# A change to a kernel

A Trainium2 kernel in raw Bass. Each change is traced through the code before it is run; then its result is given, and at the end why.

## The inputs

From the reference program:

~~~python
D_MODEL = 1024
BATCH = 1
SEQ = 512
DEPTH = 1
GRID_W = 64
CTX_LEN = 256
RET_HEADS = 4
RET_DK = 128
RET_DV = 128
RET_CHUNK = 128
WIN_HEADS = 8
WIN_KV_HEADS = 2
WIN_HEAD_DIM = 64
WINDOW = 128
WIN_BLOCK = 128
NA_HEADS = 8
NA_HEAD_DIM = 64
NA_ROWS_MAX = 8
NA_COLS = 16
N_EXPERTS = 16
EXPERT_HIDDEN = 1024
CAPACITY_FACTOR = 2
N_BRANCHES = 3
N_MOD = 6
ROPE_BASE = 10000.0
EPS = 1e-6
NEG_INF = -1e30
RET_QK = RET_HEADS * RET_DK
RET_V = RET_HEADS * RET_DV
WIN_Q = WIN_HEADS * WIN_HEAD_DIM
WIN_KV = WIN_KV_HEADS * WIN_HEAD_DIM
NA_W = NA_HEADS * NA_HEAD_DIM
IN_SPLITS = (('q_r', RET_QK), ('k_r', RET_QK), ('v_r', RET_V), ('g_r', RET_V),
             ('q_w', WIN_Q), ('k_w', WIN_KV), ('v_w', WIN_KV),
             ('q_n', NA_W), ('k_n', NA_W), ('v_n', NA_W),
             ('gates', N_BRANCHES * D_MODEL))
IN_COLS = 2 * RET_QK + 2 * RET_V + WIN_Q + 2 * WIN_KV + 3 * NA_W + N_BRANCHES * D_MODEL
KV_NAMES = ('k_r', 'v_r', 'k_w', 'v_w', 'k_n', 'v_n')
def setup_inputs(seed=0):
    out = dict(first_inputs(seed))
    for name, value in second_inputs(seed + 1).items():
        if name != "x":
            out[name + "_2"] = value
    return out
def setup_inputs(seed=0):
    import zlib
    import numpy as np
    out = dict(_drawn_inputs(seed))
    spreads = {}
    factors = {'b_mod': 2.985,
     'g_mix': 7.649,
     'g_ffn': 7.759,
     'ret_gn': 8.0,
     'win_sink': 8.0,
     'na_rpb': 8.0,
     'mla_q_norm_2': 8.0,
     'mla_kv_norm_2': 6.026,
     'gla_af_b_2': 5.416,
     'gla_ab_b_2': 5.725,
     'pool_scale_2': 4.481,
     'gla_af_w2_2': 3.973,
     'gla_ab_w2_2': 3.941,
     'gla_norm_2': 4.794}
    for name, (base, spread) in spreads.items():
        noise = np.random.default_rng([zlib.crc32(name.encode()), seed]).standard_normal(out[name].shape)
        drawn = base * np.exp(spread * noise) if base else spread * noise
        out[name] = jnp.asarray(drawn.astype(out[name].dtype))
    for name, factor in factors.items():
        out[name] = (out[name] * factor).astype(out[name].dtype)
    return out
~~~

## The kernel

This version passes the check below. Parts that the changes do not touch are left out, as marked.

~~~python
import concourse.bass as bass
from concourse import mybir
from contextlib import ExitStack
import numpy as np
P = 128
D = 1024
KT = D // P
CTX, SEQ = 256, 512
TOK = CTX + SEQ
TT = TOK // P
EPS = 1e-6
NE, CAP, FF = 16, 64, 1024
# ... lines 13 to 30 left out
def window_q_cols(t):
    return np.r_[t * 64:t * 64 + 64, (t + 4) * 64:(t + 4) * 64 + 64]
def stream_plan():
    def cols(w, lead, name, c0, n):
        return [((name, t), w, lead, None, np.arange(c0 + t * P, c0 + t * P + P)) for t in range(n)]
    def rhs(w, lead, name, c0, n, per=2):
        return [((name, i), w, lead, np.arange(i * per * P, (i + 1) * per * P), np.arange(c0, c0 + n))
                for i in range(KT // per)]
    out = []
    def mod1(b):
# ... lines 41 to 47 stand in the diff
        out += mod1(b)
    out += [(("q_w", t), "w_in", (0,), None, B1["q_w"] + window_q_cols(t)) for t in range(4)]
    out += cols("w_in", (0,), "k_w", B1["k_w"], 1) + cols("w_in", (0,), "v_w", B1["v_w"], 1)
    out += mod2(0, 0)
    out += rhs("w_in", (0,), "v_n", B1["v_n"], 512)
    out += cols("w_in", (0,), "q_n", B1["q_n"], 4) + cols("w_in", (0,), "k_n", B1["k_n"], 4)
    out += mod2(0, 1)
    win_rows = np.concatenate([window_q_cols(t) for t in range(4)])
    for f in range(0, KT, 2):
        for b, w, rows in ((0, "w_ret", None), (1, "w_win", win_rows), (2, "w_na", None)):
# ... lines 58 to 109 left out
def is_modulation(name):
    kind = name[0] if isinstance(name[0], tuple) else (name[0],)
    return kind[0] == "mod1" or kind[0] in (("mod2", 0), ("mod2", 1))
# ... lines 113 to 115 left out
PARAMS = (("bmod", 96), ("gmix", 16), ("gffn", 8), ("gfinal", 8), ("cond", 16), ("cond2", 16),
# ... lines 117 to 125 left out
CONST = (("ident", 128), ("ones", 128), ("rot_r", 128), ("rot_w", 128), ("rot_m", 128),
# ... lines 127 to 132 left out
DW = 1408
ARENA = 53184 - 2 * KT * TOK - NSLOT * UNIT - 4096 - NPAR - NCONST - 520
def constants():
# ... lines 136 to 139 left out
    put("ones", 1.0)
# ... lines 141 to 168 left out
    cm, sm = np.ones((P, SEQ), f), np.zeros((P, SEQ), f)
# ... lines 170 to 176 left out
    return {
        "consts": c,
        "t_ret": np.concatenate([*tables(128), u], 1).astype(f),
# ... lines 180 to 185 left out
FILLERS = 13
# ... lines 187 to 212 left out
def program(nc, dram, scratch, out):
# ... lines 214 to 231 left out
    with ExitStack() as ctx:
        def sbuf(name, cols):
            return ctx.enter_context(nc.sbuf_tensor(name, [P, cols], f32))
        with nc.sbuf_tensor("residual", [P, KT * TOK], f32) as R, nc.sbuf_tensor("hidden", [P, KT * TOK], f32) as H:
            R3, H3 = (a[:, :].rearrange("p (k t) -> p k t", k=KT) for a in (R, H))
# ... lines 237 to 259 left out
        def sem(name):
            if name not in sems:
                sems[name] = ctx.enter_context(nc.semaphore(name))
            return sems[name]
# ... lines 264 to 280 left out
        def C(name, n=None):
            a, b = CCOL[name]
            return con[:, a:b]
# ... lines 284 to 302 left out
        modA = split(small[:, 0:96], a=48)
        gmA = split(small[:, 96:112], a=KT)
        gmF = small[:, 112:120]
        cond = split(small[:, 120:136], a=KT)
# ... lines 307 to 332 left out
        class Eng:
# ... lines 334 to 336 left out
            def at(self, value, key):
                return value if self.it is None else self.it * self.per.get(key, 0) + value
            def next(self, name, n=1):
                self.seen[name] = self.seen.get(name, 0) + n
                return sem(name), self.at(self.seen[name], name)
            def upto(self, name, total):
                self.seen[name] = max(total, self.seen.get(name, 0))
                return sem(name), self.at(total, name)
            def sig(self, name, n=1):
                self.made[name] = self.made.get(name, 0) + n
                self.last = (sem(name), self.made[name], name)
                return sem(name), n
# ... lines 349 to 357 left out
            def taken(self, *name):
                g = group_no[name]
                return psum_free[g % 3], self.at(g // 3 + 1, "slot")
            def begin(self, it, per):
                self.it, self.per, self.start = it, per, (dict(self.seen), dict(self.made))
            def end(self, turns):
                seen, made = self.start
                for k, v in list(self.seen.items()):
                    d = v - seen.get(k, 0)
                    assert d == self.per.get(k, 0), (self.name, k, d)
                    self.seen[k] = v + (turns - 1) * d
                for k, v in list(self.made.items()):
                    self.made[k] = v + (turns - 1) * (v - made.get(k, 0))
# ... lines 371 to 373 left out
        RET = 6144
# ... lines 375 to 377 left out
        rTab = area(RET + 10240, 1024 + DW)
        rCos, rSin, rDist = rTab[:, 0:512], rTab[:, 512:1024], rTab[:, 1024:1024 + DW]
# ... lines 380 to 430 left out
        modRow = {("mod1", b): area(D * b if b < 2 else RET + 19200, D) for b in range(6)}
# ... lines 432 to 438 left out
        rSqs = split(area(12288, KT * TOK), a=KT)
# ... lines 440 to 511 left out
        def _(pe):
            E = Eng(pe, "pe")
            state = dict(g=0, tile=0, owed=0, ended=0, token=0)
            def group(*name):
                g = state["g"]
                group_no[name] = g
                state["g"] += 1
                if g >= 3:
                    pe.wait_ge(psum_free[g % 3], E.at(g // 3, "slot"))
                return psum[:, (g % 3) * 1024:(g % 3) * 1024 + 1024]
            def mm(o, lhsT, rhs, start, stop):
                return nc.tensor.matmul(o, lhsT, rhs, start=start, stop=stop)
            def flip(o, a):
                return nc.tensor.transpose(o, a, C("ident")[0:a.shape[0], 0:a.shape[0]])
            def refill(ins):
                if state["owed"]:
                    ins.then_inc(sem("weights_used"), state["owed"])
                    state["owed"] = 0
            def weights(*name):
                n = state["tile"]
                assert plan[n] == name, (plan[n], name)
                state["tile"] += 1
# ... lines 534 to 537 left out
            def done(n=1):
                for _ in range(n):
                    state["ended"] += 1
                    if state["ended"] % 2 == 0:
                        state["owed"] += 1
            def project(name, w, src, nk, chunks, M=P, src0=0):
                ps = group(*name)
# ... lines 545 to 553 left out
            def weight_parts(*name):
                weights(*name)
                i = len(split_reader)
                assert split_tiles[i] == state["tile"] - 1
                pe.wait_ge(sem("tile_split"), i + 1)
                return parts[:, i % 2, 0, :], parts[:, i % 2, 1, :]
            def project_tile(tile, name, chunks, first=False, src=(Hhi, Hlo), ready="hidden_ready"):
                hi, lo = weight_parts(*tile)
                ps = group(*name)
# ... lines 563 to 572 left out
                split_reader.append((psum_full, state["g"]))
                done()
            def project_tokens(tiles, name):
                ps = [group(*name, p) for p in range(TT // 2)]
                for i, tile in enumerate(tiles):
# ... lines 578 to 584 left out
                                         k == 0 and n == 0, k == KT - 1 and n == 2)
                                if j == 0 and t == 0 and n == 0:
                                    refill(ins)
                            if k == KT - 1 and t % 2:
                                ins.then_inc(psum_full, 1)
                    if i < len(tiles) - 1:
                        ins.then_inc(sem("token_tile_used"), 1)
                        state["token"] += 1
                        split_reader.append((sem("token_tile_used"), state["token"]))
# ... lines 594 to 604 stand in the diff
                                 k == 0, k == KT - 1)
                        if g == 0:
                            refill(ins)
                    done()
                ins.then_inc(psum_full, 1)
            def modulation_turn(name, b, free=True):
                pe.wait_ge(*E.taken(name, "row", b))
                ps = group(name, "column", b)
                for f in range(KT):
                    ins = flip(ps[:, 2 * f:2 * f + 2], modRow[name, b][0:2, f * P:(f + 1) * P])
                    if free:
                        refill(ins)
                ins.then_inc(psum_full, 1)
            def token_sums(name, srcs, tiles):
                ps = group("stat", name)
                for i, src in enumerate(srcs):
                    for t in tiles:
                        at = i * TT + t
                        ins = mm(ps[:, at:at + 1], src[:, t * P:(t + 1) * P], C("ones")[:, 0:1], True, True)
                ins.then_inc(psum_full, 1)
            def add_up(ps, k, src, tiles, weight, first=True):
                for i, t in enumerate(tiles):
                    n = weight.shape[1]
                    ins = mm(ps[:, i * n:(i + 1) * n], src[:, k, t * P:(t + 1) * P], weight,
                             k == 0 and i == 0, k == KT - 1 and i == len(tiles) - 1)
                if k == KT - 1:
                    ins.then_inc(psum_full, 1)
            def spread(name, col, tiles):
                ps = group("rstd", name)
                for t in tiles:
                    ins = mm(ps[:, t * P:(t + 1) * P], rstd[:, col + t:col + t + 1].to_broadcast([P, P]),
                             C("ident"), True, True)
                ins.then_inc(psum_full, 1)
            def statistics(name, tiles):
                pe.wait_ge(*E.next("squares_added", KT - 1))
                token_sums(name, [nRs], tiles)
                pe.wait_ge(*E.next("rstd_ready"))
                spread(name, 0, tiles)
            def rotations(name, rot, src, tiles, M=P):
                for t in tiles:
                    ps = group("rot", *name, t)
                    ins = mm(ps[0:M, 0:SEQ], rot[0:M, 0:M], src(t), True, True)
                    ins.then_inc(psum_full, 1)
            def attention(name, score, value, pw):
# ... lines 649 to 651 left out
                def scores(i):
                    ps = group("S", name, i)
# ... lines 654 to 657 left out
                def turn(i):
                    pe.wait_ge(*E.taken("S", name, i))
                    ps = group("T", name, i)
# ... lines 661 to 681 left out
                def inverse_sums(t):
                    pe.wait_ge(*E.next("rinv_ready"))
                    ps = group("R", name, t)
                    for qi in range(nq):
                        for hh in range(2):
                            col = (t % 2) * 8 + qi * 2 + hh
                            ins = mm(ps[64 * hh:64 * hh + 64, qi * P:(qi + 1) * P],
                                     rinv[:, col:col + 1].to_broadcast([P, 64]), C("ident"), True, True)
# ... lines 690 to 702 left out
            def branch_product(key, b, g, hi, lo):
                ps = group("branch", key, b, g)
# ... lines 705 to 714 left out
            def merge(key, chunks, ys, tags, src0=0, mixing=None):
# ... lines 716 to 718 left out
                for f in range(0, KT, 2):
                    for b in range(3):
# ... lines 721 to 733 left out
                        if f == 0:
                            pe.wait_ge(*E.next("branch_parts", 4))
                        for i, g in enumerate((f, f + 1)):
                            branch_product(key, b, g, split(hi, a=4)[:, :, i * P:(i + 1) * P],
                                           split(lo, a=4)[:, :, i * P:(i + 1) * P])
                        split_reader.append((psum_full, state["g"]))
                        done()
            def w_out(key, tiles, chunks):
                for f in range(KT):
# ... lines 743 to 753 stand in the diff
                project_tile(("k_r", t), ("k_r", t), ALL)
            for t in range(4):
                pe.wait_ge(*E.taken("q_r", t))
            rotations(("q_r",), C("rot_r"), lambda t: rQ[:, t, :], range(4))
            for t in range(4):
                pe.wait_ge(*E.taken("k_r", t))
            rotations(("k_r",), C("rot_r"), lambda t: rK[:, t, CTX:TOK], range(4))
            project_tokens([("v_r", i) for i in range(4)], ("v_r",))
            for t in range(4):
# ... lines 763 to 766 left out
            def ret_scores(h):
                for pr in range(3):
                    ps = group("rS", h, pr)
# ... lines 770 to 774 left out
            def ret_values(h):
                ps = group("rY", h)
# ... lines 777 to 786 left out
            for h in range(4):
                ret_scores(h)
                if h:
                    modulation_turn("mod1", 1 + h)
                modulation_sums("mod1", 2 + h, cond)
                ret_values(h)
            for h in range(4):
                pe.wait_ge(*E.taken("rY", h))
                ps = group("rmean", h)
                ins = mm(ps[:, 0:SEQ], C("ones"), A3[:, h, :], True, True)
                ins.then_inc(psum_full, 1)
            modulation_turn("mod1", 5)
# ... lines 799 to 801 left out
            pe.wait_ge(*E.next("rstd_ready"))
            for h in range(4):
                spread(("ret", h), h * TT, range(4))
# ... lines 805 to 808 left out
            ps = group("v_w")
# ... lines 810 to 815 left out
            split_reader.append((psum_full, state["g"]))
# ... lines 817 to 819 left out
            rotations(("q_w",), C("rot_w"), lambda t: wQ[:, t, :], range(4))
            pe.wait_ge(*E.taken("k_w"))
            rotations(("k_w",), C("rot_w"), lambda t: wK[:, CTX:TOK], range(1))
            pe.wait_ge(*E.next("cond2_ready"))
            modulation_sums(("mod2", 0), 0, cond2)
# ... lines 825 to 828 left out
            modulation_turn(("mod2", 0), 0)
            def win_score(ps, t, hh, qi):
# ... lines 831 to 835 left out
                if qi > 0:
                    r.append((ps[:, 512 - L:512 - L + P], C("ident"), C("wleft"), False, qi == 3))
                if qi < 3:
                    r.append((ps[:, 512 - P:512], C("ident"), C("wright"), False, True))
# ... lines 840 to 847 left out
            modulation_sums(("mod2", 0), 1, cond2)
# ... lines 849 to 855 left out
            modulation_turn(("mod2", 0), 1)
# ... lines 857 to 873 left out
            statistics("ffn", range(2, TT))
            modulation_sums(("mod2", 0), 2, cond2)
            pe.wait_ge(*E.next("router_loaded", 16))
            ps = [group("router", n) for n in range(2)]
# ... lines 878 to 886 left out
            modulation_sums(("mod2", 1), 0, cond2)
            def hidden_turn(tt):
                ps = group("HT", tt)
# ... lines 890 to 895 left out
            ps = group("affT")
# ... lines 897 to 900 left out
            modulation_turn(("mod2", 0), 2)
            modulation_turn(("mod2", 1), 0)
            modulation_sums(("mod2", 1), 2, cond2)
            pe.wait_ge(*E.next("slots_ready"))
            ps = group("pos")
            for tt in range(4):
                ins = nc.tensor.transpose(ps[:, tt * NE:(tt + 1) * NE], eC[0:NE, tt * P:(tt + 1) * P],
                                          C("ident")[0:NE, 0:NE])
            ins.then_inc(psum_full, 1)
            def slot_turn(q):
                ps = group("PG", q)
# ... lines 912 to 916 left out
            def gather(tag, chosen, ready=lambda tt: None):
                ps = group(tag, "XE")
# ... lines 919 to 933 left out
            def gathered_turn(tag):
                pe.wait_ge(*E.taken(tag, "XE"))
                ps = group(tag, "XT")
# ... lines 937 to 939 left out
            def expert_product(tag, kind, j, src, before=lambda e, k: None,
                               after=lambda e, k: None):
                ps = group(tag, kind)
# ... lines 943 to 958 left out
            def pair(tag, named, j, following):
                g = state["g"] - 1
# ... lines 961 to 977 left out
                else:
                    pe.wait_ge(*E.next("context_squares", KT))
                    ps = group("stat", "context")
                    for k in range(KT):
                        add_up(ps, k, cSq, range(2), C("ones")[:, 0:1])
                pe.wait_ge(*E.next("expert_hidden"))
                ps = group(tag, "HF")
# ... lines 985 to 1009 left out
            modulation_turn(("mod2", 1), 2, free=False)
# ... lines 1011 to 1018 left out
            while state["g"] % 3:
                ps = group("pad", state["g"])
                ins = mm(ps[:, 0:2], C("ident"), C("ident")[:, 0:2], True, True)
                ins.then_inc(psum_full, 1)
            assert state["owed"] == 1 and state["tile"] % 2 == 0, state
            assert state["ended"] == state["tile"]
            turns = PAIRS - 1
            with pe.Fori(0, turns) as it:
# ... lines 1027 to 1029 left out
                assert state["owed"] == 1
                E.end(turns)
            state["g"] += 6 * (turns - 1)
            state["tile"] += 48 * (turns - 1)
            state["ended"] = state["tile"]
            pair("last", PAIRS - 1, PAIRS - 1, None)
            pe.wait_ge(*E.taken("last", "exp_down"))
            for q in range(4):
                ps = group("comb", q)
# ... lines 1039 to 1044 left out
            ps = group("stat", ("pre", 0))
            for k in range(KT):
                pe.wait_ge(*E.next("norm_squares"))
                add_up(ps, k, iSq, range(4), finalSquared[:, k, :])
            pe.wait_ge(*E.next("rstd_ready"))
            spread(("pre", 0), 0, range(TT))
            for l in LAYERS:
                own = ALL if l == 0 else IMG
                if l == 1:
                    modulation_sums(("mod2", 1), 1, cond2)
                    modulation_turn(("mod2", 1), 1)
                    ps = group("stat", ("pre", 1))
                    for k in range(KT):
                        pe.wait_ge(*E.next("norm_squares"))
                        add_up(ps, k, rSqs, range(TT), C("ones")[:, 0:1])
                    pe.wait_ge(*E.next("rstd_ready"))
                    spread(("pre", 1), 0, range(TT))
# ... lines 1062 to 1069 left out
                for d in range(2):
                    for t in range(2):
                        ps = group("decay", l, d, t)
# ... lines 1073 to 1085 left out
                for d in range(2):
                    for cp in range(3):
                        ps = group("KT", l, d, cp)
# ... lines 1089 to 1102 left out
                for d, order in enumerate(SCAN):
                    for c in order[:-1]:
                        ps = group("U", l, d, c)
# ... lines 1106 to 1115 left out
                for c in OWN_CHUNKS[l]:
                    QI, QS, KS, QZ = gChunk(c % 2)
                    pe.wait_ge(*E.next("chunk_operands"))
                    ps = group("A", l, c)
# ... lines 1120 to 1131 left out
                    ps = group("Y", l, c)
# ... lines 1133 to 1148 left out
                pe.wait_ge(*E.next("rstd_ready"))
                spread(("qn", l), 0, OWN_CHUNKS[l])
                spread(("kvn", l), TT, range(TT))
                pe.wait_ge(*E.next("rope_key_ready"))
                ps = group("rot", "kr", l)
                ins = mm(ps[64:96, 0:SEQ], C("rot_m")[64:96, 64:96], mKR[64:96, CTX:TOK], True, True)
# ... lines 1155 to 1160 left out
                def rotation(h):
                    pe.wait_ge(*E.taken("uq", l, h))
                    rotations(("uq", l), C("rot_m"), lambda i: mQ[0:96, i, CTX:TOK], (h,), M=96)
# ... lines 1164 to 1166 left out
                def values(t):
                    ps = group("uv", l, t)
# ... lines 1169 to 1174 left out
                pe.wait_ge(*E.next("rstd_ready"))
                for h in range(4):
                    spread(("gla", l, h), h * TT, OWN_CHUNKS[l])
# ... lines 1178 to 1210 left out
                def mixing():
                    w = split(weights("pool_w", l)[:, 0:512], a=4)
                    for g in range(4):
                        pe.wait_ge(*E.next("pooled"))
                        ps = group("mixed", l, g)
# ... lines 1216 to 1221 left out
                if l == 0:
                    ps = group("rstd", "final")
                    for t in range(4):
                        ins = mm(ps[:, t * P:(t + 1) * P], rFinal[:, t:t + 1].to_broadcast([P, P]), C("ident"),
# ... lines 1226 to 1228 left out
                statistics(("post", l), OWN_CHUNKS[l])
            assert state["tile"] == len(plan) and len(split_reader) == len(split_tiles)
            totals["groups"] = state["g"]
        @block.scalar
        def _(act):
            E = Eng(act, "act")
            act_ = nc.scalar.activation
            def square(src, k, view):
# ... lines 1237 to 1239 left out
                act_(view(dst), view(src[:, k, :]), ACT.Square).then_inc(*E.sig("squares_ready"))
                if k == KT - 1:
                    E.seen["squares_added"] += 3
            def squares(src, view=lambda a: a, before=None):
                for k in range(KT):
                    if before:
                        before(k)
                    square(src, k, view)
            def root(name, pick):
                act.wait_ge(*E.own())
                act_(tick[:, 7:8], C("eps"), ACT.Sqrt)
                act.wait_ge(*E.taken("stat", name))
                act_(pick(rstd), pick(var), ACT.Sqrt).then_inc(*E.sig("std_ready"))
            def pick_tokens(c0, n):
                return lambda a: a[:, c0:c0 + n]
            def pick_heads(t0, t1):
                return lambda a: split(a, h=4)[:, :, t0:t1]
            ahead_of = dict(owed=0, passed=0)
            def high():
                i = E.made.get("high_written", 0)
                if i in after_modulation[ahead_of["passed"]:]:
                    ahead_of["owed"] += 1
# ... lines 1262 to 1267 left out
            def high_again():
                ahead_of["passed"] += 1
                owed, ahead_of["owed"] = ahead_of["owed"], 0
                for _ in range(owed):
                    high()
            def modulation_rows(name, b):
                act.wait_ge(*E.written(name, "row", b))
                ps = cols(name, "row", b)
                for g in range(4):
                    ins = act_(modRow[name, b][0:2, g * 256:(g + 1) * 256], ps[32 * g:32 * g + 2, 0:256], ACT.Copy)
                ins.then_inc(*E.read(name, "row", b))
# ... lines 1279 to 1344 left out
            def gates(key, chunks):
                base = E.seen.get("merged_ready", 0)
# ... lines 1347 to 1379 left out
                        if b in parted(key):
                            high()
                for k in range(KT - 2, KT):
                    merged_high(k)
            act.wait_ge(*E.next("params_loaded", 16))
            act_(cond.rearrange("p a b -> p (a b)"), Pm("cond"), ACT.Silu).then_inc(*E.sig("cond_ready"))
            act_(cond2.rearrange("p a b -> p (a b)"), Pm("cond2"), ACT.Silu).then_inc(*E.sig("cond2_ready"))
            act_(lt1, Pm("decay"), ACT.Abs).then_inc(*E.sig("act_step"))
            act.wait_ge(*E.own())
# ... lines 1389 to 1401 stand in the diff
            for t in range(4):
                evac(("k_r", t), tok_view(rK[:, t, :], ALL), ALL, ahead=True)
            token_evac(("v_r",), rV)
            for t in range(4):
                evac(("g_r", t), rSG[:, t, :], IMG, func=ACT.Silu, ahead=True)
            for h in range(4):
                act.wait_ge(*E.next("exponent_ready"))
                e = rE if h % 2 == 0 else YC[:, 0:DW]
                act_(e, e, ACT.Exp).then_inc(*E.sig("decay_ready"))
                if h:
                    modulation_rows("mod1", 1 + h)
                    evac(("rY", h - 1), A3[:, h - 1, :], n=512)
            modulation_rows("mod1", 5)
            high_again()
            evac(("rY", 3), A3[:, 3, :], n=512)
            for h in range(4):
                act.wait_ge(*E.taken("rmean", h))
                act_(rSq[:, h, :], A3[:, h, :], ACT.Square).then_inc(*E.sig("head_squares"))
            root("ret", pick_heads(0, 4))
            act.wait_ge(*E.own())
            act_(tick[:, 0:1], C("eps"), ACT.Copy).then_inc(*E.sig("act_stage_done"))
# ... lines 1423 to 1426 left out
            modulation_rows(("mod2", 0), 0)
# ... lines 1428 to 1432 left out
            act_(tick[:, 0:1], C("eps"), ACT.Copy).then_inc(*E.sig("act_stage_done"))
            token_evac(("v_n",), nV)
            act.wait_ge(*E.own())
            far, near = dram["values"][0:448, :], dram["values"][448:SEQ, :]
# ... lines 1437 to 1449 left out
            act.dma_start(nV[:, 2:TT, :], dram["values"].rearrange("(a p) n -> p a n", p=P))\
# ... lines 1451 to 1459 left out
            modulation_rows(("mod2", 0), 1)
# ... lines 1461 to 1465 left out
            act_(tick[:, 0:1], C("eps"), ACT.Copy).then_inc(*E.sig("act_stage_done"))
# ... lines 1467 to 1470 left out
            for k in range(KT):
# ... lines 1472 to 1474 left out
                square(R3, k, img)
            root("ffn", pick_tokens(2, 4))
            shift_in(modA, 24, IMG, parted=False)
            modulation_rows(("mod2", 0), 2)
            act.wait_ge(*E.own())
            act_(tick[:, 0:1], C("eps"), ACT.Copy).then_inc(*E.sig("act_stage_done"))
# ... lines 1481 to 1491 left out
            modulation_rows(("mod2", 1), 0)
# ... lines 1493 to 1495 left out
            modulation_rows(("mod2", 1), 2)
# ... lines 1497 to 1522 left out
            for k in range(KT):
                act_(cSq[:, k, :], R3[:, k, 0:CTX], ACT.Square).then_inc(*E.sig("context_squares"))
            pair("last", None)
            for k in range(KT):
                act.wait_ge(*E.next("residual_ready"))
                act_(iSq[:, k, :], img(R3[:, k, :]), ACT.Square).then_inc(*E.sig("norm_squares"))
            for l in LAYERS:
                own = ALL if l == 0 else IMG
                view = (lambda a: a) if l == 0 else img
                if l == 1:
                    modulation_rows(("mod2", 1), 1)
                    for k in range(KT):
                        act.wait_ge(*E.next("residual_updated" if k < POOL_ADDS else "residual_updated_late"))
                        act_(rSqs[:, k, :], R3[:, k, :], ACT.Square).then_inc(*E.sig("norm_squares"))
                root(("pre", l), pick_tokens(0, TT))
# ... lines 1538 to 1563 left out
                def staged(s):
                    return sem(f"spilled{s}"), 16 * E.made.get(f"spilled{s}", 0)
                def fill(i):
# ... lines 1567 to 1574 left out
                    act.dma_start(dram["spill"][i, :, c0:TOK], stage[:, c0:TOK]).then_inc(sem(f"spilled{s}"), 16)
                    E.made[f"spilled{s}"] = E.made.get(f"spilled{s}", 0) + 1
# ... lines 1577 to 1621 left out
                act_(tick[:, 0:1], C("eps"), ACT.Copy).then_inc(*E.sig("act_stage_done"))
# ... lines 1623 to 1625 left out
                spilled = lambda i: dram["spill"][i:i + 4, :, c0:TOK].rearrange("a p n -> p a n")
                act.dma_start(mKV, dram["spill"][0, :, :]).then_inc(sem("latent_reloaded"), 16)
# ... lines 1628 to 1630 left out
                for t in range(2):
                    act_(view(mSq[:, t, :]), view(mRaw[:, t, :]), ACT.Square).then_inc(*E.sig("head_squares"))
                act.wait_ge(*E.next("latent_reloaded", 16))
                act_(mSq[:, 2, :], mKV, ACT.Square).then_inc(*E.sig("head_squares"))
                act.wait_ge(*E.next("rank_variances"))
                root(("kvn", l), pick_tokens(0 if l == 0 else 2, 2 * TT if l == 0 else 2 * TT - 2))
                for h in range(4):
                    act_(view(gSq[:, h, :]), view(YG[:, h, :]), ACT.Square).then_inc(*E.sig("head_squares"))
                fill(FILLERS - 1)
                root(("gla", l), pick_heads(0 if l == 0 else 2, TT))
# ... lines 1641 to 1655 left out
                act_(tick[:, 0:1], C("eps"), ACT.Copy).then_inc(*E.sig("act_stage_done"))
# ... lines 1657 to 1685 left out
                root(("post", l), pick_tokens(*((0, TT) if l == 0 else (2, 4))))
        @block.vector
        def _(dve):
# ... lines 1689 to 1695 left out
            def add_squares(view=lambda a: a):
                for k in range(1, KT):
                    add_square(k, view)
            def inverse(c0, n):
                dve.wait_ge(*E.next("std_ready"))
                V.reciprocal(rstd[:, c0:c0 + n], rstd[:, c0:c0 + n]).then_inc(*E.sig("rstd_ready"))
            def inverse_std(name, c0, n, size):
                dve.wait_ge(*E.written("stat", name))
                ps = cols("stat", name)
                ts_(var[:, c0:c0 + n], ps[:, c0:c0 + n], 1.0 / size, EPS, ALU.mult, ALU.add)\
                    .then_inc(*E.read("stat", name))
                inverse(c0, n)
            def spread_done(name):
                dve.wait_ge(*E.own())
                V.memset(tick[:, 3:4], 0.0).then_inc(*E.read("rstd", name))
            def scale_in(name, gain):
                dve.wait_ge(*E.written("rstd", name))
                ps = cols("rstd", name)
                for k in range(KT):
# ... lines 1715 to 1721 stand in the diff
                    dve.wait_ge(*E.next("hidden_high"))
                    tt_(Hlo[:, k, :], H3[:, k, :], Hhi[:, k, :], ALU.subtract).then_inc(*E.sig("hidden_ready"))
                for k in range(KT):
# ... lines 1725 to 1730 stand in the diff
                low(KT - 2)
                low(KT - 1)
            def rope(name, x, cos, sin, tmp, mark=True):
                dve.wait_ge(*E.written("rot", *name))
                ps = cols("rot", *name)
                dve.wait_ge(*E.own())
                p0, p1 = (64, 96) if name[0] == "kr" else (0, x.shape[0])
                tt_(tmp, ps[p0:p1, 0:SEQ], sin, ALU.mult).then_inc(*E.read("rot", *name))
                tt_(x, x, cos, ALU.mult).then_inc(*E.sig("dve_step"))
# ... lines 1740 to 1845 left out
            def modulation_add(name, b, mod, bias):
                dve.wait_ge(*E.written(name, "column", b))
                ps = cols(name, "column", b)
                tt_(mod[:, 8 * b:8 * b + 8, :], split(ps[:, 0:16], a=8), split(Pm(bias)[:, 16 * b:16 * b + 16], a=8),
                    ALU.add).then_inc(*E.read(name, "column", b))
                dve.wait_ge(*E.taken(name, "column", b))
            def gained(gm, mod, gain):
                stt(gm, mod[:, 8:16, :], 1.0, split(Pm(gain), a=KT), ALU.add, ALU.mult).then_inc(*E.sig("dve_step"))
                dve.wait_ge(*E.own())
            dve.wait_ge(*E.next("params_loaded", 16))
            dve.wait_ge(*E.next("consts_loaded", 16))
            ts_(nsink, Pm("sink"), -1.0, None, ALU.mult)
            V.memset(finalSquared[:, :, 0:1], 1.0)
            by_feature = lambda a: a.rearrange("p (a b) -> p a b", b=1)
            tt_(finalSquared[:, :, 1:2], by_feature(Pm("gfinal")), by_feature(Pm("gfinal")), ALU.mult)
            dve.wait_ge(*E.next("decay_ln"))
            ts_(lt2, Pm("decay"), 0.0, None, ALU.min).then_inc(*E.sig("dve_step"))
            dve.wait_ge(*E.own())
            tt_(lg, lt2, lt1, ALU.subtract).then_inc(*E.sig("dve_step"))
            dve.wait_ge(*E.own())
# ... lines 1866 to 1877 stand in the diff
            for t in range(4):
                rope(("k_r", t), rK[:, t, CTX:TOK], rCos, rSin, rTmp[:, 0:512])
            def exponents(h):
                e = rE if h % 2 == 0 else YC[:, 0:DW]
                x2 = YB[:, 0:DW]
                dve.wait_ge(*E.own())
                ts_(x2, rDist, 0.0, lg[:, 4 + h:5 + h], ALU.min, ALU.mult)
                ts_(e, rDist, 0.0, lg[:, h:h + 1], ALU.max, ALU.mult).then_inc(*E.sig("dve_step"))
                dve.wait_ge(*E.own())
                tt_(e, e, x2, ALU.add).then_inc(*E.sig("exponent_ready"))
            exponents(0)
            for h in range(4):
# ... lines 1890 to 1911 left out
                if h:
                    modulation_add("mod1", 1 + h, modA, "bmod")
# ... lines 1914 to 1917 left out
            modulation_add("mod1", 5, modA, "bmod")
            stt(gmF.rearrange("p (a b) -> p a b", b=1), modA[:, 32:40, 0:1], 1.0,
# ... lines 1920 to 1922 left out
            dve.wait_ge(*E.written("stat", "ret"))
            ps = cols("stat", "ret")
            ts_(by_head(var), by_head(ps[:, 0:4 * TT]), 1.0 / P, EPS, ALU.mult, ALU.add)\
                .then_inc(*E.read("stat", "ret"))
            dve.wait_ge(*E.next("std_ready"))
            V.reciprocal(by_head(rstd), by_head(rstd)).then_inc(*E.sig("rstd_ready"))
# ... lines 1929 to 1948 left out
            modulation_add(("mod2", 0), 0, modB[0], "bmod20")
# ... lines 1950 to 1954 left out
            modulation_add(("mod2", 0), 1, modB[0], "bmod20")
# ... lines 1956 to 1964 left out
            for f in range(KT):
                dve.wait_ge(*E.written("out", 0, f))
                ps = cols("out", 0, f)
                stt(R3[:, f, CTX:TOK], ps[:, 0:SEQ], modA[:, 16 + f, 0:1], R3[:, f, CTX:TOK],
                           ALU.mult, ALU.add).then_inc(*E.read("out", 0, f))
                dve.wait_ge(*E.taken("out", 0, f))
                V.tensor_copy(tick[:, 4:5], R3[:, f, TOK - 1:TOK]).then_inc(*E.sig("residual_ready"))
# ... lines 1972 to 2016 left out
            modulation_add(("mod2", 0), 2, modB[0], "bmod20")
            modulation_add(("mod2", 1), 0, modB[1], "bmod21")
# ... lines 2019 to 2022 left out
            slots = C("slots").unsqueeze(1).to_broadcast([P, NE, CAP])
# ... lines 2024 to 2039 left out
            modulation_add(("mod2", 1), 2, modB[1], "bmod21")
# ... lines 2041 to 2051 left out
            def pair(tag, following):
                for f in range(KT):
                    dve.wait_ge(*E.next("combine_product"))
                    stt(R3[:, f, CTX:TOK], psum[:, (6 + f % 2) * 512:(7 + f % 2) * 512], modA[:, 40 + f, 0:1],
                        R3[:, f, CTX:TOK], ALU.mult, ALU.add).then_inc(*E.sig("combined"))
# ... lines 2057 to 2062 left out
                if not following:
                    dve.wait_ge(*E.written("stat", "context"))
                    ts_(var[:, 0:2], cols("stat", "context")[:, 0:2], 1.0 / D, EPS, ALU.mult, ALU.add)\
                        .then_inc(*E.read("stat", "context"))
# ... lines 2067 to 2086 left out
            for q in range(4):
                dve.wait_ge(*E.written("comb", q))
                ps = cols("comb", q)
                for i in range(2):
                    f = 2 * q + i
                    ins = stt(R3[:, f, CTX:TOK], ps[:, i * 512:(i + 1) * 512], modA[:, 40 + f, 0:1],
                              R3[:, f, CTX:TOK], ALU.mult, ALU.add)
                    if i == 0:
                        ins.then_inc(*E.sig("residual_ready"))
                    else:
                        ins.then_inc(*E.read("comb", q))
                        dve.wait_ge(*E.taken("comb", q))
                        V.tensor_copy(tick[:, 4:5], R3[:, f, TOK - 1:TOK]).then_inc(*E.sig("residual_ready"))
# ... lines 2100 to 2102 left out
            dve.wait_ge(*E.written("stat", ("pre", 0)))
            both = split(cols("stat", ("pre", 0))[:, 0:8], a=4)
            by_tile = lambda a: a.rearrange("p (a b) -> p a b", b=1)
            V.tensor_copy(by_tile(scaled), both[:, :, 1:2])
            ts_(by_tile(var[:, 2:6]), both[:, :, 0:1], 1.0 / D, EPS, ALU.mult, ALU.add)\
                .then_inc(*E.read("stat", ("pre", 0)))
            dve.wait_ge(*E.taken("stat", ("pre", 0)))
# ... lines 2110 to 2122 left out
            tt_(rstd[:, 2:6], rFinal, rstd[:, 8:12], ALU.mult).then_inc(*E.sig("rstd_ready"))
# ... lines 2124 to 2126 left out
            for l in LAYERS:
# ... lines 2128 to 2130 left out
                if l == 0:
# ... lines 2132 to 2134 left out
                    scale_and_part(("pre", l), lambda k, c: gmB[:, k, 1:2] if c else gmC[:, k:k + 1])
                else:
                    modulation_add(("mod2", 1), 1, modB[1], "bmod21")
# ... lines 2138 to 2140 left out
                    scale_and_part(("pre", l), lambda k, c: gmB[:, k, c:c + 1])
# ... lines 2142 to 2155 left out
                for a in range(4):
                    for c in range(TT):
                        sl = slice(c * P, (c + 1) * P)
                        ins = V.tensor_tensor_scan(gB[:, a, sl], C("ones"), gLM[:, a, sl], 0.0,
# ... lines 2160 to 2232 left out
                for c in OWN_CHUNKS[l]:
# ... lines 2234 to 2240 left out
                    for AT, d, m in ((gAT, 0, "upper"), (back, 1, "lower")):
                        for t in range(2):
                            o = AT[:, t * 256:(t + 1) * 256].rearrange("p (b s n) -> p s b n", b=2, s=4)
                            at = (2 * d + t) * 256
                            ins = tt_(o, ps[:, at:at + 256].rearrange("p (s b n) -> p s b n", s=4, b=2),
                                      C(m).rearrange("p (s n) -> p s n", s=4).unsqueeze(2)
# ... lines 2247 to 2255 left out
                dve.wait_ge(*E.written("stat", ("qn", l)))
                ps = cols("stat", ("qn", l))
# ... lines 2258 to 2260 left out
                tt_(v, v, ps[:, TT + q0:TT + q0 + qn], ALU.add).then_inc(*E.read("stat", ("qn", l)))
                dve.wait_ge(*E.taken("stat", ("qn", l)))
                ts_(v, v, 1.0 / 256, EPS, ALU.mult, ALU.add).then_inc(*E.sig("rank_variances"))
                dve.wait_ge(*E.written("stat", ("kvn", l)))
                ps = cols("stat", ("kvn", l))
                ts_(var[:, TT:2 * TT], ps[:, 0:TT], 1.0 / 128, EPS, ALU.mult, ALU.add)\
                    .then_inc(*E.read("stat", ("kvn", l)))
# ... lines 2268 to 2286 left out
                dve.wait_ge(*E.written("stat", ("gla", l)))
                ps = cols("stat", ("gla", l))
                ts_(own_cols(var), own_cols(ps[:, 0:4 * TT]), 1.0 / P, EPS, ALU.mult, ALU.add)\
                    .then_inc(*E.read("stat", ("gla", l)))
                dve.wait_ge(*E.next("std_ready"))
                V.reciprocal(own_cols(rstd), own_cols(rstd)).then_inc(*E.sig("rstd_ready"))
# ... lines 2293 to 2342 left out
                if l == 0:
                    dve.wait_ge(*E.written("rstd", "final"))
                    ps = cols("rstd", "final")
                    for k in range(KT):
                        stt(R3[:, k, CTX:TOK], R3[:, k, CTX:TOK], Pm("gfinal")[:, k:k + 1], ps[:, 0:SEQ],
                            ALU.mult, ALU.mult)
                    spread_done("final")
                add_squares(view)
# ... lines 2351 to 2360 left out
                dve.wait_ge(sem("update_ready"), E.made["update_ready"])
                for k in range(POOL_ADDS, KT):
                    tt_(view(R3[:, k, :]), view(R3[:, k, :]), view(mOUT[:, k, :]), ALU.add)\
                        .then_inc(*E.sig("residual_updated_late"))
                dve.wait_ge(*E.own())
        @block.gpsimd
        def _(pool):
            E = Eng(pool, "pool")
            G_ = nc.gpsimd
# ... lines 2370 to 2376 stand in the diff
                    t = split_tiles[i]
# ... lines 2378 to 2384 stand in the diff
            pool.dma_start(area(WIN + 3584, 1024), dram["t_win"]).then_inc(sem("win_tables_loaded"), 16)
            pool.wait_ge(*E.own())
            G_.memset(wKb[0:64, :], 0.0).then_inc(*E.sig("second_keys_padded"))
            pool.wait_ge(*E.own())
            low(2)
            pool.dma_start(nB, split(dram["bias"], h=8)).then_inc(sem("bias_loaded"), 16)
            pool.wait_ge(*E.own())
            G_.memset(tick[:, 2:3], 0.0).then_inc(*E.sig("pool_stage_done"))
            pool.wait_ge(*E.next("act_stage_done"))
# ... lines 2394 to 2399 left out
            low(12)
# ... lines 2401 to 2404 left out
            low(36)
            pool.wait_ge(*E.written("gate", 0, 2, KT - 1))
            pool.dma_start(R3[:, :, CTX:TOK], dram["acts"][:, :, CTX:TOK]).then_inc(sem("residual_reloaded"), 16)
            pool.dma_start(R3[:, :, 0:CTX], dram["ctx2"]).then_inc(sem("ctx2_loaded"), 16)
            low(6)
# ... lines 2410 to 2413 left out
            pool.dma_start(eWR, dram["router"]).then_inc(sem("router_loaded"), 16)
            for l in LAYERS:
# ... lines 2416 to 2422 left out
                pool.dma_start(scratch[:, :, kept], R3[:, :, kept]).then_inc(sem("residual_saved"), 16)
                low(24)
# ... lines 2425 to 2428 left out
                pool.dma_start(area(MW, 1024), dram["t_mla"]).then_inc(sem("mla_tables_loaded"), 16)
                low(2)
# ... lines 2431 to 2434 left out
                pool.dma_start(pCnt, dram["t_count"]).then_inc(sem("counts_loaded"), 16)
# ... lines 2436 to 2444 left out
                for g in range(4):
                    pool.wait_ge(*E.taken("px", l, g))
                    low(1 if g < 3 else 4)
# ... lines 2448 to 2469 left out
                low(21 + 4 * len(parted(("l", l))))
                pool.wait_ge(*E.written("gate", ("l", l), 2, KT - 1))
                pool.wait_ge(*E.next("residual_saved", 16))
                pool.dma_start(R3[:, :, kept], scratch[:, :, kept]).then_inc(sem("residual_reloaded"), 16)
                if l == 0:
                    pool.dma_start(R3[:, :, 0:CTX], dram["ctx2"]).then_inc(sem("residual_reloaded"), 16)
                low(6)
                pool.wait_ge(sem("residual_reloaded"), 16 * (l + 3))
                for k in range(POOL_ADDS):
                    pool.wait_ge(*E.upto("update_ready", KT * l + k + 1))
                    v = slice(0, TOK) if l == 0 else slice(CTX, TOK)
                    G_.tensor_tensor(R3[:, k, v], R3[:, k, v], mOUT[:, k, v], ALU.add)\
                        .then_inc(*E.sig("residual_updated"))
        @block.sync
        def _(sp):
            def load(u, s, used=None):
                if used is not None:
                    sp.wait_ge(sem("weights_used"), used)
                sp.dma_start(slot(s), dram["weights"][u, :, :]).then_inc(loaded[s], 16)
# ... lines 2489 to 2515 left out
            for k in range(KT):
# ... lines 2517 to 2519 left out
                sp.dma_start(out[:, k, :], R3[:, k, CTX:TOK]).then_inc(sem("output_written"), 16)
# ... lines 2521 to 2545 left out
def pack_params(x):
# ... lines 2547 to 2551 left out
    vals = {
        "bmod": twice(x["b_mod"][0]), "gmix": twice(x["g_mix"][0]), "gffn": col(x["g_ffn"][0]),
        "gfinal": col(x["g_final"]), "cond": both(x["c"][0], x["c_ctx"]),
# ... lines 2555 to 2567 left out
def kernel(**inputs):
# ... lines 2569 to 2584 left out
    dram = {k[3:]: nc.dram_tensor(k, v.shape, f32, kind="ExternalInput").ap() for k, v in arrays.items()}
    out = nc.dram_tensor("out_x", (P, KT, SEQ), f32, kind="ExternalOutput").ap()
    dram["spill"] = nc.dram_tensor("spilled_projections", (FILLERS, P, TOK), f32, kind="Internal").ap()
    dram["values"] = nc.dram_tensor("neighbourhood_values", (SEQ, 512), f32, kind="Internal").ap()
    scratch = nc.dram_tensor("saved_residual", (P, KT, TOK), f32, kind="Internal").ap()
    program(nc, dram, scratch, out)
    got = run_bass_kernel_spmd(nc, [arrays], core_ids=[0]).results[0]["out_x"]
    return got.transpose(1, 0, 2).reshape(D, SEQ).T.reshape(1, SEQ, D)
~~~

## The check

Each version is built for the chip and then run in the instruction-level simulator with its race detector on. The run must end, and the outputs must be finite and agree with the reference within bounds. A version can fail by a data race, a semaphore race, a deadlock, NaN or inf, wrong values, a read of memory that it has not written, or a refusal by the build. The simulator fills memory that was never written with NaN and refuses most reads of bytes that still belong to an earlier tile.

## Change 1, to the kernel above

~~~diff
--- before.py
+++ after.py
@@ -41,7 +41,7 @@
         return rhs("w_mod", (0,), ("mod1", b), b * D, D, per=1)
     def mod2(l, b):
         return rhs("mod_w_2", (l,), (("mod2", l), b), b * D, D, per=1)
-    out += mod1(0) + mod1(1)
+    out += mod1(1) + mod1(0)
     out += cols("w_in", (0,), "q_r", B1["q_r"], 4) + cols("w_in", (0,), "k_r", B1["k_r"], 4)
     out += rhs("w_in", (0,), "v_r", B1["v_r"], 512) + cols("w_in", (0,), "g_r", B1["g_r"], 4)
     for b in range(2, 6):
@@ -594,11 +594,12 @@
                     else:
                         split_reader.append((psum_full, state["g"]))
                     done()
-            def modulation_sums(name, b, c):
+            def modulation_sums(name, b, c, each=lambda k: None):
                 ps = group(name, "row", b)
-                if state["owed"] and (name, b) != ("mod1", 1):
+                if state["owed"]:
                     refill(mm(ps[0:2, 512:513], C("ident")[:, 0:2], C("ident")[:, 0:1], True, True))
                 for k in range(KT):
+                    each(k)
                     w = weights((name, b), k)
                     for g in range(4):
                         ins = mm(ps[32 * g:32 * g + 2, 0:256], c[:, k, :], w[:, g * 256:(g + 1) * 256],
@@ -743,11 +744,18 @@
                     project_tile(tiles(f), ("out", key, f), chunks, first=f == 0, src=(mHi, mLo),
                                  ready="merged_parts")
             pe.wait_ge(*E.next("cond_ready"))
-            modulation_sums("mod1", 0, cond)
             modulation_sums("mod1", 1, cond)
+            pe.wait_ge(*E.next("consts_loaded", 16))
+            modulation_turn("mod1", 1)
+            mix = group("stat", "mix")
+            def residual_sums(k):
+                for i in {0: range(4), 2: range(4, 6), 4: range(6, 8)}.get(k, ()):
+                    pe.wait_ge(*E.next("norm_squares"))
+                    add_up(mix, i, rSqs, range(TT), C("ones")[:, 0:1])
+            modulation_sums("mod1", 0, cond, each=residual_sums)
+            pe.wait_ge(*E.next("rstd_ready"))
+            spread("mix", 0, range(TT))
             modulation_turn("mod1", 0)
-            modulation_turn("mod1", 1)
-            statistics("mix", range(TT))
             for t in range(4):
                 project_tile(("q_r", t), ("q_r", t), IMG, first=t == 0)
             for t in range(4):
@@ -1389,13 +1397,15 @@
             act_(lt2, lt1, ACT.Exp, scale=-1.0).then_inc(*E.sig("act_step"))
             act.wait_ge(*E.own())
             act_(lt1, lt2, ACT.Ln, bias=1.0).then_inc(*E.sig("decay_ln"))
+            modulation_rows("mod1", 1)
             act.wait_ge(*E.next("residual_loaded", 16))
+            for k in range(KT):
+                act_(rSqs[:, k, :], R3[:, k, :], ACT.Square).then_inc(*E.sig("norm_squares"))
+            root("mix", pick_tokens(0, TT))
             modulation_rows("mod1", 0)
-            squares(R3)
-            modulation_rows("mod1", 1)
             high()
             high()
-            root("mix", pick_tokens(0, TT))
+            act.wait_ge(*E.taken("mod1", "column", 0))
             shift_in(modA, 0, ALL)
             for t in range(4):
                 evac(("q_r", t), rQ[:, t, :], IMG, ahead=True)
@@ -1715,7 +1725,7 @@
                     stt(H3[:, k, CTX:TOK], R3[:, k, CTX:TOK], gain(k, 0), ps[:, CTX:TOK],
                         ALU.mult, ALU.mult).then_inc(*E.sig("scaled_ready"))
                 spread_done(name)
-            def scale_and_part(name, gain):
+            def scale_and_part(name, gain, between=lambda: None):
                 dve.wait_ge(*E.written("rstd", name))
                 ps = cols("rstd", name)
                 def low(k):
@@ -1725,6 +1735,8 @@
                     stt(H3[:, k, 0:CTX], R3[:, k, 0:CTX], gain(k, 1), ps[:, 0:CTX], ALU.mult, ALU.mult)
                     stt(H3[:, k, CTX:TOK], R3[:, k, CTX:TOK], gain(k, 0), ps[:, CTX:TOK],
                         ALU.mult, ALU.mult).then_inc(*E.sig("scaled_ready"))
+                    if k == 1:
+                        between()
                     if k >= 2:
                         low(k - 2)
                 spread_done(name)
@@ -1866,12 +1878,11 @@
             ts_(lg[:, 4:8], lg[:, 4:8], -1.0, None, ALU.mult).then_inc(*E.sig("dve_step"))
             dve.wait_ge(*E.own())
             dve.wait_ge(*E.next("residual_loaded", 16))
-            add_squares()
-            modulation_add("mod1", 0, modA, "bmod")
             modulation_add("mod1", 1, modA, "bmod")
             gained(gmA, modA, "gmix")
             inverse_std("mix", 0, TT, D)
-            scale_and_part("mix", lambda k, c: gmA[:, k, c:c + 1])
+            scale_and_part("mix", lambda k, c: gmA[:, k, c:c + 1],
+                           between=lambda: modulation_add("mod1", 0, modA, "bmod"))
             dve.wait_ge(*E.next("ret_tables_loaded", 16))
             for t in range(4):
                 rope(("q_r", t), rQ[:, t, :], rCos, rSin, rTmp[:, 0:512])
@@ -2370,7 +2381,6 @@
             pool.dma_start(par[:, :], dram["params"]).then_inc(sem("params_loaded"), 16)
             pool.dma_start(con[:, :], dram["consts"]).then_inc(sem("consts_loaded"), 16)
             pool.dma_start(R3, dram["acts"]).then_inc(sem("residual_loaded"), 16)
-            pool.dma_start(rTab, dram["t_ret"]).then_inc(sem("ret_tables_loaded"), 16)
             def low(n=1):
                 for _ in range(n):
                     i = E.made.get("tile_split", 0)
@@ -2378,7 +2388,9 @@
                     pool.wait_ge(*E.next("high_written"))
                     G_.tensor_tensor(parts[:, i % 2, 1, :], tile_at(t), parts[:, i % 2, 0, :],
                                      ALU.subtract).then_inc(*E.sig("tile_split"))
-            low(22)
+            low(2)
+            pool.dma_start(rTab, dram["t_ret"]).then_inc(sem("ret_tables_loaded"), 16)
+            low(20)
             G_.memset(tick[:, 2:3], 0.0).then_inc(*E.sig("pool_stage_done"))
             pool.wait_ge(*E.next("act_stage_done"))
             pool.wait_ge(*E.next("dve_stage_done"))
~~~

### Trace

1. The hunks, in order.
- Plan: the tiles of `("mod1", 1)` now stream before those of `("mod1", 0)`.
- PE `modulation_sums`: new `each(k)` callback, and the exemption for `("mod1", 1)` is removed from the extra refill matmul.
- PE start: row 1, a new wait on `consts_loaded`, column 1, group `("stat", "mix")` filled inside row 0, then `spread`, then column 0. `statistics("mix", ...)` goes.
- ACT start: row 1, eight squares into `rSqs` with `norm_squares`, `root("mix")`, row 0, two `high()`, and a wait for column 0 to be read. `squares(R3)` goes.
- DVE helper: `between()` is called after k = 1.
- DVE start: `add_squares()` goes, and the `mod1` 0 addition moves into `between`.
- Pool: the `rTab` load moves behind `low(2)`, and `low(22)` becomes 2 + 20.

2. Does the plan match the reader? PE calls `weights((name, b), k)` with b = 1 and then b = 0, k = 0..7 each. The plan holds `(("mod1", 1), 0..7)` and then `(("mod1", 0), 0..7)`, so `assert plan[n] == name` holds. Sixteen tiles still come before `q_r`.

3. Refills. Row 1 starts with `owed` 0, so the extra matmul that reads `ident` is not issued before the constants. The eight `done()` calls leave `owed` 1 after the last tile. `modulation_turn("mod1", 1)` pays it on its first flip, and row 0 starts with `owed` 0. Row 0 again leaves 1, which column 0 pays. No load waits on an increment that never comes.

4. PSUM groups: row 1 g=0 (slot 0), column 1 g=1 (slot 1), stat g=2 (slot 2), row 0 g=3 (slot 0), rstd g=4 (slot 1), column 0 g=5 (slot 2). Group 3 waits for `psum_free[0] >= 1`, given by ACT's row 1 read. Group 4 needs `psum_free[1] >= 1`, DVE's column 1 addition. Group 5 needs `psum_free[2] >= 1`, DVE's stat read. Each comes from an instruction that does not wait on the group it frees.

5. Could `psum_full` be met by the wrong group, since g=3 is opened before g=2 is filled? The `each` calls take i = 0..3 at k = 0, 4 and 5 at k = 2, and 6 and 7 at k = 4. At i = 7 `add_up` increments `psum_full` to 3. Row 0 increments it to 4 after k = 7. The Trainium skill says matmuls complete in program order, so the counts follow the group numbers.

6. Interleaved accumulation. Slot 2 begins at column 2048, bank 4. Row 0 uses bank 0. The start flag at i = 0, t = 0 clears bank 4 only, and the remaining five token columns overwrite on clear bits, then add for i = 1..7. The row sums in bank 0 are untouched.

7. Counts. ACT makes eight `norm_squares` and PE takes 4 + 2 + 2 = 8. The removed `squares`, `add_squares` and `statistics` form a matched set on `squares_ready` and `squares_added`, with PE's wait of `KT - 1` gone too. Later counts are relative to the same counters.

8. Does the table load overwrite squares still being read? `rSqs` is area 12288..18432 and `rTab` is 16384..18816, so they overlap by 2048 columns. The load follows `low(2)`, which needs two `high_written`. ACT issues those after `root("mix")`, whose `E.taken("stat", "mix")` needs DVE's read, which needs PE's last `add_up`. That chain orders both the writes and the reads of `rSqs` before the DMA. `modRow` 0 and 1 occupy 0..2047, clear of it. DVE waits for `ret_tables_loaded` before `rope`.

9. Deadlock around `between`. DVE after k = 1 waits for column 0. PE needs row 0 read by ACT. ACT gets there after `root`, which waits only for DVE's stat read. PE also needs `rstd_ready`, given by DVE before it enters `scale_and_part`. ACT's wait for column 0 then passes, and `hidden_high` follows for `low(0)`. No cycle. The values are right too: `gained` reads `mod[:, 8:16]`, which is b = 1, and `shift_in` reads b = 0 only after its addition.

10. The removed block also took waits with it. What ordered the ACT's first read of constants? `root` runs `act_(tick[:, 7:8], C("eps"), ACT.Sqrt)` before it waits on `E.taken("stat", name)`. `C` returns `con[:, a:b]`, and the writer is `pool.dma_start(con[:, :], dram["consts"]).then_inc(sem("consts_loaded"), 16)`. Before the change, ACT's square path kept pace with `squares_added`: `E.seen["squares_added"] += 3` accounts for only part of the seven additions, which suggests waits on the rest in the lines left out. DVE adds only after its own `consts_loaded` wait. The old `root` also stood behind row 0 and row 1.

11. ACT's waits ahead of the new `root`, listed: `params_loaded`; its own steps; row 1 written (`psum_full` >= 1); `residual_loaded`; own `norm_squares`. Row 1 comes from PE after `cond_ready` and weight loads only; PE's new `consts_loaded` wait stands after row 1's increment, so it passes nothing to ACT here. DVE's wait on constants is not carried either, since nothing from DVE is awaited before the tick instruction.

12. Does `residual_loaded` stand in for it? The three Pool DMAs are issued in the order params, consts, R3. The Trainium skill's page on DMA states that two DMAs through the same engine are not ordered in their writes, and that only the full completion semaphore shows landed data. So the residual's count of 16 does not by itself prove the write of `con` complete. The read of the `eps` column and the DMA write of `con` are left without a stated order. In time the constants will nearly always be there, so the value would not suffer; only the tick scratch takes it.

13. Remaining places. PE's `C("ones")` and `ident` reads follow its new wait. ACT's later `C("eps")` reads follow `taken("stat", "mix")`, behind DVE's wait. `spread` reads `rstd` after `rstd_ready`. No other unordered pair shows.

14. Weighing. Values, counts, slots and the `rSqs`/`rTab` overlap close. One place stays open: `root("mix")` reads `C("eps")` on ACT with no wait on `consts_loaded`, direct or through another engine, because the handshake with DVE went with `squares`. The forecast is a data race on `con`. It is moderated because the residual DMA follows the constants on one queue, and a detector that takes such DMAs as ordered would let it through.

Verdict before the run: it fails with a data race (chance of passing: 45 in 100).

### Result

The version passed the check. It also gave the right result on a Trainium2 chip.

## Why change 1 passed

A near version failed with a data race:

~~~text
RaceCondition: Single-core race (core 0)
READ(consts_sb) without proper synchronization with prior op WRITE(consts_sb) that updates consts_loaded to 16, but this READ only waited on consts_loaded >= 0. The prior op is SDMA packets on SWDGE queue 0 (qPoolDynamic) engines 0,1,2,3,4,5,6,7,8,9,10,11,12,13,14,15 (#1 on engine 0).
Prior Instruction I-18891 :  PL DMACopy out=[dt.float32@consts_sb_set:[[1217, 128], [1, 1217]]] in=[dt.float32@in_consts_set:[[1217, 128], [1, 1217]]] queue=qPoolDynamic mode=Copy oob_is_err=True cce_op=AluOpType.bypass single_packet=False ant_dge_precooked=False  update:S[consts_loaded]+=16
[cut]
~~~

From that version to this one:

~~~diff
--- before.py
+++ after.py
@@ -746,4 +746,5 @@
             pe.wait_ge(*E.next("cond_ready"))
             modulation_sums("mod1", 1, cond)
+            pe.wait_ge(*E.next("consts_loaded", 16))
             modulation_turn("mod1", 1)
             mix = group("stat", "mix")
@@ -1405,4 +1406,5 @@
             high()
             high()
+            act.wait_ge(*E.taken("mod1", "column", 0))
             shift_in(modA, 0, ALL)
             for t in range(4):
~~~

The easiest break is a read of the constants before they land. Row 1's column turn is now PE's first use of `ident`, and every wait before it leads back only to `params_loaded`, weight loads and ACT's row 1 copy, which ACT issues before its wait on `residual_loaded`. `pe.wait_ge(*E.next("consts_loaded", 16))` closes this. The near version lacks that line, and its message reports a READ of `consts_sb` that "only waited on consts_loaded >= 0". The printed part does not name the reader, but the code leaves one: the flip in `modulation_turn("mod1", 1)`. DVE has its own constants wait, ACT's read in `root` is the same in both versions, and PE's later reads stand behind `norm_squares`, which ACT signals after `residual_loaded`. The other added line, ACT's wait for column 0, stands after `root`. It orders the reads of `modA` in `shift_in` after DVE's addition and has no part in the race on `consts_sb`.

The starting kernel had no such PE wait printed there. Its first turn waited for ACT to read row 0, and ACT did that after `residual_loaded`.

ACT's `C("eps")` read in `root` still stands behind `residual_loaded`. Pool issues constants before the residual on the same queue, and the message lists engines 0 to 15 for the constants. By the Trainium skill's DMA page, every SWDGE engine posts its own increment, as a strongly ordered write that lands after all earlier writes of that engine. Sixteen increments of the residual therefore cover the constants. That rule comes from the skill page; both passes agree with it. The simulator and the chip run passed.

The trace in hindsight. The forecast was wrong. Step 12 went wrong: "the residual's count of 16 does not by itself prove the write of `con` complete". It used the rule that data writes of two DMAs are unordered, and overlooked that the semaphore increment is strongly ordered on each engine. `con` spans 128 partitions and its load is issued before that of R3, so all 16 engines are covered. Step 14 repeats the error where it says that `root("mix")` stays open with no wait on the constants "direct or through another engine": the wait on `residual_loaded` orders that read.

Step 10 assumed that the removed squares handshake had protected ACT's read, leaning partly on lines left out. The printed starting kernel shows another protection: ACT waited on `residual_loaded` there too, and PE's first `ident` read had no constants wait of its own and was ordered only through ACT's row 0 copy, which came after that wait. That was a sign that the residual's semaphore carries the constants.

Step 11 did see that PE's new wait passes nothing to ACT, which is correct. Step 13 closed the PE reads in one clause, though they were where the real risk lay. The slot, bank and overlap counts of steps 4, 6 and 8 hold.

To carry over. When start-up work is reordered ahead of a load's wait, trace each engine's first read of the constants to a semaphore. A later DMA's full count covers an earlier one if both are on the same queue and it posts from every engine that the earlier one used, after it.
